# A change to a kernel

A Trainium2 kernel in raw Bass. Each change is traced through the code before it is run; then its result is given, and at the end why.

## The inputs

From the reference program:

~~~python
D_MODEL = 1024
BATCH = 1
SEQ = 256
DEPTH = 2
N_HEADS = 16
HEAD_DIM = D_MODEL // N_HEADS
ROPE_THETA = 10000.0
N_MIXERS = 2
DN_ALPHA = (2 * DEPTH) ** 0.25
DN_BETA = (8 * DEPTH) ** -0.25
LN_EPS = 1e-5
NEG = -1e30
FORCE = 1e9
NSA_KV_GROUPS = 4
NSA_HPG = N_HEADS // NSA_KV_GROUPS
NSA_KV_DIM = NSA_KV_GROUPS * HEAD_DIM
NSA_CMP_LEN = 32
NSA_CMP_STRIDE = 16
NSA_CMP_HIDDEN = 256
NSA_SEL_BLOCK = 64
NSA_SEL_TOPN = 16
NSA_WINDOW = 512
NSA_QB = 64
NSA_IN_DIM = D_MODEL + 6 * NSA_KV_DIM + 3 * N_HEADS
MOBA_BLOCK = 256
MOBA_TOPK = 3
MOBA_QB = 16
MOBA_IN_DIM = 3 * D_MODEL
N_EXPERTS = 16
N_GROUPS = 4
EXPERTS_PER_GROUP = N_EXPERTS // N_GROUPS
TOP_K = 2
D_EXPERT = 512
N_NSA_LAYERS = (DEPTH + 1) // 2
N_MOBA_LAYERS = DEPTH // 2
kernel_name = 'nsa_moba_interleaved_grouped_moe_deepnorm'
~~~

## The kernel

This version passes the check below. Parts that the changes do not touch are left out, as marked.

~~~python
from collections import namedtuple
from contextlib import ExitStack
import numpy as np
import concourse.bass as bass
from concourse import mybir
F32 = mybir.dt.float32
F32R = mybir.dt.float32r
BF16 = mybir.dt.bfloat16
I32 = mybir.dt.int32
ALU = mybir.AluOpType
ACT = mybir.ActivationFunctionType
AX = mybir.AxisListType
P = 128
D, S = 1024, 256
T = S // P
KJ = D // P
H, DH = 16, 64
G, HPG = 4, 4
UNIT = 512
# ... lines 20 to 22 left out
CL, CS = 32, 16
NC = (S - CL) // CS + 1
CH = 256
E, EG = 16, 4
# ... lines 27 to 34 left out
CONST = {}
# ... lines 36 to 42 left out
def constants():
    c = np.zeros((P, NCONST), np.float32)
    def put(name, a):
        at, n = CONST[name]
# ... lines 47 to 60 left out
    tiles = lambda a: a.reshape(T, P, -1).transpose(1, 0, 2)
# ... lines 62 to 77 left out
def build(nc, x, consts, w_in0, w_out0, cmp_kw1, cmp_kw2, cmp_vw1, cmp_vw2, cmp_kpos, cmp_vpos,
          w_in1, w_out1, router_w, router_b, w_gate, w_up, w_down, ln_g, ln_b, ln_cols, out):
    ctx = ExitStack()
    with ctx:
        def sb(name, shape, dt=F32):
            return ctx.enter_context(nc.sbuf_tensor(name, shape, dt))
# ... lines 84 to 90 left out
        for n in range(SLOT):
            with ExitStack() as room:
                if n:
                    room.enter_context(nc.sbuf_tensor(f"below_slot{n}", [P, n, KJ * UNIT], F32))
                slot_r.append(room.enter_context(nc.sbuf_tensor(f"slot{n}_r", [P, KJ * UNIT], F32R)))
        ring = sb("ring", [P, SLOT, KJ * UNIT])
        wh = sb("wh", [P, WBUF, UNIT], F32R)
        wl = sb("wl", [P, WBUF, UNIT], F32R)
        cst = sb("cst", [P, NCONST])
        X = sb("X", [P, T, D])
        xh = sb("xh", [P, KJ, S], F32R)
        xl = sb("xl", [P, KJ, S], F32R)
        R2, R2r = sb_twice("R2", [P, T * D])
        R3, R3r = sb_twice("R3", [P, T * D])
        R4, R4r = sb_twice("R4", [P, T * D])
# ... lines 106 to 112 stand in the diff
        cmaskb = sb("cmaskb", [P, T, CS], BF16)
        over = sb("over", [1, 2], I32)
        ps = ctx.enter_context(nc.psum_tensor("ps", [P, 8, 512], F32))
        def const(name):
            at, n = CONST[name]
            return cst[:, at:at + n]
        ident = const("ident")
# ... lines 120 to 137 stand in the diff
        FIRST_HI = [parts(R3r[:, :]) + parts(R4r[:, 0:D]) + parts(R56r[:, 5 * D:6 * D]),
                    parts(R2r[:, :]) + parts(R56r[:, 2 * D:3 * D]) + parts(R56r[:, 5 * D:6 * D])]
        Y = R4[:, :].rearrange("p (a c) -> p a c", a=T)
        yT = R3[:, :].rearrange("p (j t) -> p j t", j=KJ)
        Xp = [v[:, :, :].rearrange("p j t -> p (j t)").rearrange("p (a j c) -> p a j c", a=T, j=KJ) for v in (xh, xl)]
# ... lines 143 to 151 stand in the diff
        raw = R2[:, :].rearrange("p (a g u c) -> p a g u c", a=T, g=2 * G, u=2)
        hg = R4[:, D:D + CH]
        hgT = R4[:, D + 256:D + 384].rearrange("p (k c) -> p k c", k=2)
        w2 = R4[:, D + 512:D + 768].rearrange("p (w k c) -> p w k c", w=2, k=2)
        kcT = R4[:, D + 768:D + 832]
        Pc = R4[:, D:D + 512]
        vblk = R4[:, D + 512:D + 768].rearrange("p (u c) -> p u c", u=2)
        vcols = R3[:, D + 256:D + 768].rearrange("p (k u c) -> p k u c", k=2, u=2)
        PTc = R3[:, D + 256:D + 768].rearrange("p (u t) -> p u t", u=2)
        kca = R3[:, D:D + 64]
        kcb = R3[:, D + 64:D + 128]
        kcr = R3[:, D + 128:D + 256]
# ... lines 164 to 166 left out
        gate_w = wh[:, 0:WBUF:2].rearrange("p b (j k c) -> p b j k c", j=KJ // 2, k=2)
        gate_T = R3[:, D + 768:D + 1024]
        both = R4[:, D + 832:D + 896]
        Y_BANK, LOGITS = [4, 5, 6, 5], [4, 7]
        Pm = wh[:, 0].rearrange("p (a e c) -> p a e c", a=T, e=4)
        GP = R4[:, 3 * FE:4 * FE].rearrange("p (a e c) -> p a e c", a=T, e=4)
        PmT = wl[:, 2].rearrange("p (b a c) -> p b a c", b=2, a=T)
# ... lines 174 to 182 stand in the diff
        half = tiny(T)
        rstd = tiny(T)
        less = tiny(1)
        rb = tiny(E)
        sc = tiny(T * E).rearrange("p (a e) -> p a e", a=T)
        bs = tiny(T * E).rearrange("p (a e) -> p a e", a=T)
        cg = tiny(T * E * EG)
        ch = tiny(E)
        rank = tiny(T * E)
        sel2 = tiny(E)
        gs = tiny(EG)
# ... lines 194 to 210 left out
        cmpw_used = sem("cmpw_used")
        wo_hi, wo_lo = sem("wo_hi"), sem("wo_lo")
        bconst, blank = sem("bconst"), sem("blank")
        out_done = sem("out_done")
        round_over = sem("round_over")
        dve_step, pool_step = sem("dve_step"), sem("pool_step")
        LS = namedtuple("LS", "xt xh xt_sb proj rope_mul roped copied tr tr_copied s_done mx exp coef scaled "
# ... lines 218 to 225 stand in the diff
        c_scored, c_less, c_exp, c_scaled, c_t, c_t_sb = (sem(f"cmp_{n}") for n in "scored less exp scaled t t_sb".split())
        LN = namedtuple("LN", "stats rstd x_ready")
        N = LN(*(sem(f"ln_{n}") for n in LN._fields))
        def ready(k, t, w):
            return 2 * (k * T + t) + w + 1
        RT = namedtuple("RT", "scaled stats y_sb grw xt xt_sb logits fixed score sel pos hot table over xp xl ln_in")
        R = RT(*(sem(f"route_{n}") for n in RT._fields))
        rbase = [RT(*[0] * len(RT._fields)), RT(scaled=1, stats=4, y_sb=4, grw=1, xt=4, xt_sb=4, logits=T, fixed=T, score=T, sel=T, pos=T, hot=1, table=1, over=1,
                                               xp=2 * T, xl=2 * T, ln_in=32)]
# ... lines 235 to 272 left out
        def wait_consumed(eng, what):
# ... lines 274 to 279 left out
            elif n in OUT:
                l, w = divmod(OUT.index(n), 2)
                eng.wait_ge(L.mix, base[l].mix + T + w + 1)
            elif n in U0:
                l = U0.index(n)
                eng.wait_ge(L.proj, base[l].proj + T)
# ... lines 286 to 291 left out
        def wait_buffer(eng, c):
# ... lines 293 to 295 left out
            if c == GATES:
                eng.wait_ge(L.proj, 11)
                return
            l, v, j = (0, c // KJ, c % KJ) if c < GATES else (1, (c - GATES - 1) // KJ, (c - GATES - 1) % KJ)
            if j == KJ - 1:
                eng.wait_ge(L.proj, base[l].proj + 2 * (v + 2))
            else:
                eng.wait_ge(w_used, (4 * l + v) * (KJ - 1) + j + 1)
        def ropes(l, n):
# ... lines 305 to 319 stand in the diff
            n = sum(WO_AT[:m])
            return [(n, WO[n])] if l == 0 and WO_AT[m] else []
        block = ctx.enter_context(nc.Block())
        @block.sync
        def _(sp):
            def unit_src(u):
                if u < 5:
                    return w_in0[:, NSA_COLS[u]:NSA_COLS[u] + UNIT]
                if u < 7:
                    return w_out0[:, (u - 5) * UNIT:(u - 4) * UNIT]
# ... lines 330 to 332 left out
            def slot_free(what):
                if BEFORE[AT[what]]:
                    wait_consumed(sp, BEFORE[AT[what]])
                elif SLOT_OF[AT[what]] == SLOT:
                    l = what[1] // (6 * PAIRS)
                    sp.wait_ge(L.mix, base[l].mix + 2 * T)
# ... lines 339 to 376 left out
            def load_ln(k, signal):
                l, s = k // 2, k % 2
                sp.dma_start(lnw[:, 0], ln_g[l, s:s + 1].to_broadcast([P, D])).then_inc(signal, 16)
                sp.dma_start(lnw[:, 1], ln_b[l, s:s + 1].to_broadcast([P, D])).then_inc(signal, 16)
# ... lines 381 to 411 left out
            for l in range(2):
# ... lines 413 to 419 left out
                sp.wait_ge(L.pt, B.pt + ITEMS[l])
# ... lines 421 to 438 left out
            sp.dma_start(out[P:S, 0:UNIT], X[:, 1, 0:UNIT]).then_inc(out_done, 16)
            sp.wait_ge(L.scaled, base[1].scaled + ITEMS[1] + 1)
            sp.dma_start(out[P:S, UNIT:D], X[:, 1, UNIT:D]).then_inc(out_done, 16)
            sp.wait_ge(out_done, 48)
        def bc(ap, axis, n):
            ap = ap.unsqueeze(axis)
            shape = list(ap.shape)
            shape[axis] = n
            return ap.to_broadcast(shape)
        V = [R4[:, 0:D].rearrange("p (a c) -> p a c", a=T), R4[:, :].rearrange("p (a c) -> p a c", a=T)]
        kT = R3[:, :].rearrange("p (j t) -> p j t", t=S)
        @block.tensor
        def _(pe):
            mm, tp = nc.tensor.matmul, nc.tensor.transpose
            def transpose_tile(a, signal, bank, wait):
# ... lines 454 to 462 left out
            def project(l, i):
                B = base[l]
                n = 2 * i
                if n >= 4:
                    if ropes(l, n - 3):
                        pe.wait_ge(L.rope_mul, B.rope_mul + ropes(l, n - 3))
                    if copies(l, n - 3):
                        pe.wait_ge(L.copied, B.copied + copies(l, n - 3))
                for j in range(KJ):
                    c = chunk(U0[l] + i, j)
                    pe.wait_ge(w_lo, c + 1)
                    for a in range(T):
                        to, tok = ps[:, (n + a) % 4, :], slice(a * P, (a + 1) * P)
# ... lines 476 to 478 left out
                        if j == KJ - 1:
                            last.then_inc(L.proj, 1)
                    if j < KJ - 1:
                        last.then_inc(w_used, 1)
            def project_first(l):
                B = base[l]
                for a in range(T):
                    for j in range(KJ):
                        if j % 4 == 0:
                            pe.wait_ge(L.xt_sb, B.xt_sb + 2 * a + j // 4 + 1)
                        if a == 0:
                            pe.wait_ge(first_lo, KJ * l + j + 1)
                        to, tok = ps[:, a, :], slice(a * P, (a + 1) * P)
# ... lines 492 to 494 left out
                        if j == KJ - 1:
                            last.then_inc(L.proj, 1)
                        if a == 0 and j == (6, 4)[l]:
                            transpose_x(l, 1)
            def transpose_x(l, a):
                transpose_tile(a, L.xt, 2 * a, (lambda w: pe.wait_ge(x_in[a], 16)) if l == 0 else
                               (lambda w: pe.wait_ge(N.x_ready, ready(1, a, w))))
            def transpose_roped(l, r):
                B = base[l]
                pe.wait_ge(L.roped, B.roped + r + 1)
                if r >= 2:
                    pe.wait_ge(L.tr_copied, B.tr_copied + r - 1)
                elif l == 0:
                    pe.wait_ge(stat_done, 4)
                narrow = l == 0 and r < 4
                for b in range(2 if narrow else 4):
                    st = stage[r % 2]
                    last = tp(ps[:, 4 + r % 2, b * P:(b + 1) * P], st[:, b * P:(b + 1) * P], ident)
# ... lines 513 to 519 stand in the diff
                    pe.wait_ge(bconst, 3)
# ... lines 521 to 571 stand in the diff
                pe.wait_ge(v_blocks, 1)
                for a in range(2):
                    mm(ps[:, 6 + a, 0:T * P], identb[:, :], bc(cmaskb[:, :, :], 2, H // 2), start=True, stop=False,
                       skip_group_check=True)
                for t in range(T):
                    for jq in range(H // 2):
                        for a in range(2):
                            h, g = slice(64 * a, 64 * a + 64), 2 * (jq // 4) + a
                            at = t * P + jq * CS
                            last = mm(ps[:, 6 + a, at:at + CS], qT[h, jq, t * P:(t + 1) * P], kcT[h, g * CS:(g + 1) * CS],
                                      start=False, stop=True, skip_group_check=True)
                last.then_inc(c_scored, 1)
            def compressed_probs_transposed():
                pe.wait_ge(c_scaled, 1)
                for u in range(2):
                    for t in range(T):
                        at = (t * 2 + u) * P
                        last = tp(ps[:, 7, u * S + t * P:u * S + (t + 1) * P], Pc[:, at:at + P], ident)
                last.then_inc(c_t, 1)
            def attention(l):
                n = ITEMS[l]
                for m in range(n + 3):
                    if m < n:
                        scores(l, m)
                    elif m < n + T:
                        pe.wait_ge(L.exp, base[l].exp + m - 1)
# ... lines 598 to 609 left out
            def mix_out(l, a, w, js):
# ... lines 611 to 614 left out
                for j in js:
                    if a == 0 and w == 0:
                        pe.wait_ge(L.ot_sb, B.ot_sb + j + 1)
                    if a == 0 and j >= pieces and (j == pieces or j % 4 == 0):
                        pe.wait_ge(*landing(("unit", u), j // 4))
                    to, tok = ps[:, 2 * a + w, :], slice(a * P, (a + 1) * P)
# ... lines 621 to 627 left out
                if j == KJ - 1:
                    last.then_inc(L.mix, 1)
# ... lines 630 to 632 left out
            def transpose_y(l, a, w):
# ... lines 634 to 637 left out
                last.then_inc(R.xt, 1)
            def logits(l, a, w):
                pe.wait_ge(R.xt_sb, rbase[l].xt_sb + (2 if a == 0 else 3 + w))
# ... lines 641 to 649 left out
            def count_before(a):
                before, ones = const("before"), const("ones")
                to = ps[:, LOGITS[a], 3 * E:4 * E]
# ... lines 653 to 657 left out
                for b in range(T):
                    last = mm(ps[0:1, 7, 4 * E:5 * E], ones[:, 0:1], sel[:, b], start=False, stop=(b == T - 1),
                              skip_group_check=True)
# ... lines 661 to 668 left out
            def gather_rows(bank, js, n):
                rows = X[:, 1].rearrange("p (c j) -> p j c", j=KJ)
# ... lines 671 to 704 left out
            def from_hidden(rd, slots, order, second=None):
                for n, (k, w) in enumerate(order):
                    if second and n == 4:
                        for to in second:
                            pe.wait_ge(*landing(to, 1))
                    for e in range(2):
                        at = (2 * k + w) * UNIT
# ... lines 712 to 723 left out
            def experts(l):
# ... lines 725 to 727 left out
                for bank in range(4):
                    gather_rows(bank, (2 * bank, 2 * bank + 1), 4 * SLOTS).then_inc(rd.gathered, 1)
# ... lines 730 to 798 left out
            for l in range(2):
# ... lines 800 to 807 left out
                if l == 0:
                    pe.wait_ge(L.copied, B.copied + 2)
# ... lines 810 to 838 left out
                    pe.wait_ge(L.rope_mul, B.rope_mul + ropes(0, 6))
# ... lines 840 to 860 left out
                    last.then_inc(L.proj, 1)
# ... lines 862 to 864 left out
                    tp(ps[:, 7, 256:320], kcr[0:64, :], ident[0:64, 0:64]).then_inc(kct, 1)
# ... lines 866 to 894 left out
                pe.wait_ge(R.scaled, C.scaled + 1)
# ... lines 896 to 908 left out
        def _(act):
            copy = nc.scalar.copy
            def split_hi(u, j):
# ... lines 912 to 915 left out
                copy(wh[:, c % WBUF], in_slot(("unit", u))[:, j * UNIT:(j + 1) * UNIT]).then_inc(w_hi, 1)
            def tr_copy(l, r):
                B = base[l]
                act.wait_ge(L.tr, B.tr + r + 1)
# ... lines 920 to 927 left out
                copy(dst, ps[:, 4 + r % 2, 0:n * P].rearrange("p (b t) -> p b t", b=n)).then_inc(L.tr_copied, 1)
            def copy_rows(rd, xe, bank, js, n):
                copy(xe[:, js.start:js.stop, 0:n], ps[:, bank, :].rearrange("p (j c) -> p j c", c=n)).then_inc(rd.xa, 1)
# ... lines 931 to 968 left out
            for l in range(2):
                B, C = base[l], rbase[l]
                def x_hi(a, ws=range(2)):
                    for w in ws:
                        n = 2 * a + w
                        act.wait_ge(L.xt, B.xt + n + 1)
                        copy(xh[:, 4 * w:4 * w + 4, a * P:(a + 1) * P], ps[:, n, :].rearrange("p (j t) -> p j t", j=4)
                             ).then_inc(L.xh, 1)
                def first_unit_hi(js=range(KJ)):
                    for j in js:
# ... lines 979 to 984 left out
                        copy(FIRST_HI[l][j], in_slot(("unit", U0[l]))[:, j * UNIT:(j + 1) * UNIT]).then_inc(first_hi, 1)
# ... lines 986 to 994 left out
                if l == 0:
                    for i in range(1, 5):
                        for j in range(KJ):
                            split_hi(i, j)
                            if i == 1 and j in (1, 3):
                                n = j // 2
                                act.wait_ge(L.proj, B.proj + n + 1)
                                copy(raw[:, n], bc(ps[:, n, :].rearrange("p (g c) -> p g c", g=2 * G), 2, 2)).then_inc(L.copied, 1)
# ... lines 1003 to 1005 left out
                            if i in (2, 3) and j in (4, 7):
                                n = 2 * (i - 1) + j // 7
                                act.wait_ge(L.proj, B.proj + n + 1)
                                act.wait_ge(L.rope_mul, n - 1)
                                c = 256 * (n // 2 - 1)
                                copy(V[0][:, n % 2, c:c + 256], ps[:, n % 4, 256:512]).then_inc(L.copied, 1)
# ... lines 1012 to 1015 left out
                    copy(gate_w[:, :, :, 0, 0:3 * H], wgt.rearrange("p (b j) c -> p b j c", b=2)).then_inc(w_hi, 1)
# ... lines 1017 to 1019 left out
                    copy(hgT, ps[:, 7, 0:2 * P].rearrange("p (k c) -> p k c", k=2)[:, :, 0:64]).then_inc(hgt_sb, 1)
                    for k in range(2):
                        copy(vcols[:, k].rearrange("p u (i c) -> p u i c", i=4),
                             bc(ps[:, 7, k * P + 64:(k + 1) * P].rearrange("p (u c) -> p u c", u=2), 2, 4)).then_inc(hgt_sb, 1)
                    act.wait_ge(gates_t, 1)
                    copy(gate_T, ps[:, 2, 0:S]).then_inc(gates_t_sb, 1)
                    act.wait_ge(L.proj, B.proj + 11)
                    nc.scalar.activation(gates, ps[:, 2, S:S + 128].rearrange("p (a h) -> p a h", a=T)[:, :, 0:3 * H],
                                         ACT.Sigmoid).then_inc(L.copied, 1)
# ... lines 1029 to 1031 left out
                    copy(kcT, ps[:, 7, 256:320]).then_inc(kct_sb, 1)
                else:
                    def values(c):
                        act.wait_ge(L.proj, B.proj + 9 + c)
                        copy(V[1][:, c % 2, (c // 2) * UNIT:(c // 2 + 1) * UNIT], ps[:, c % 4, :]).then_inc(L.copied, 1)
                    for i in range(1, 6):
                        for j in range(KJ):
                            split_hi(7 + i, j)
                            if i >= 2 and j in (1, 2):
                                tr_copy(1, 2 * (i - 2) + j - 1)
                            if i == 5 and j in (4, 6):
                                values(j // 2 - 2)
                    values(2)
                    values(3)
# ... lines 1046 to 1061 stand in the diff
                        copy(WO_HI[w][j], in_slot(("unit", OUT[w]))[:, j * UNIT:(j + 1) * UNIT]).then_inc(wo_hi, 1)
                    if l == 0 and m == 1:
                        act.wait_ge(c_less, 1)
                        nc.scalar.activation(Pc, Pc, ACT.Exp).then_inc(c_exp, 1)
                def rows_copy(a, w):
                    if (a, w) == (1, 1):
                        act.wait_ge(L.mix, B.mix + 4)
                    else:
                        act.wait_ge(R.stats, C.stats + 2 * a + w + 1)
                    copy(Y[:, a, w * UNIT:(w + 1) * UNIT], ps[:, 2 * a + w, :]).then_inc(R.y_sb, 1)
                def rows_transposed(a, w):
                    n = 2 * a + w
                    act.wait_ge(R.xt, C.xt + n + 1)
                    copy(yT[:, 4 * w:4 * w + 4, a * P:(a + 1) * P], ps[:, Y_BANK[n], :].rearrange("p (j t) -> p j t", j=4)
                         ).then_inc(R.xt_sb, 1)
                def rows_hi(a, w):
                    c = slice(64 * w, 64 * w + 64)
                    act.wait_ge(N.x_ready, ready(2 * l, a, w))
                    if a == 0 and w == 0:
                        act.wait_ge(L.mix, B.mix + 3)
                    copy(Xp[0][:, a, :, c], X[:, a].rearrange("p (c j) -> p j c", j=KJ)[:, :, c]).then_inc(R.xp, 1)
# ... lines 1083 to 1106 left out
                if l == 1:
                    act.wait_ge(R.scaled, C.scaled + 2)
# ... lines 1109 to 1111 left out
        def _(pool):
            tt = nc.gpsimd.tensor_tensor
            steps = [0]
            def step(ins):
                steps[0] += 1
                ins.then_inc(pool_step, 1)
                pool.wait_ge(pool_step, steps[0])
            def rows_lo(l, t):
                for w in range(2):
                    c = slice(64 * w, 64 * w + 64)
                    pool.wait_ge(R.xp, rbase[l].xp + 2 * t + w + 1)
                    tt(Xp[1][:, t, :, c], X[:, t].rearrange("p (c j) -> p j c", j=KJ)[:, :, c],
                       Xp[0][:, t, :, c], ALU.subtract).then_inc(R.xl, 1)
            def weigh(rd, e0, n):
                return tt(GP[:, :, 0:n], Pm[:, :, 0:n], bc(gate[:, :, e0], 3, SLOTS), ALU.mult).then_inc(rd.gp, 1)
# ... lines 1127 to 1142 left out
            step(nc.gpsimd.memset(half, -0.5))
            for l in range(2):
                B, C = base[l], rbase[l]
                for r in range(8):
                    pool.wait_ge(L.rope_mul, B.rope_mul + r + 1)
                    n = 256 if l == 0 and r < 4 else UNIT
                    tt(stage[r % 2][:, 0:n], stage[r % 2][:, 0:n], rope_b[r % 2][:, 0:n], ALU.add).then_inc(L.roped, 1)
                    if l == 0 and r == 7:
                        pool.wait_ge(kc_rope, 1)
                        n = 64
                        tt(kcr[0:n, :].rearrange("p (u c) -> p u c", u=2), bc(kca[0:n, :], 1, 2), bc(kcb[0:n, :], 1, 2),
# ... lines 1154 to 1160 stand in the diff
                           ALU.subtract).then_inc(wo_lo, 1)
                def first_unit_lo(js):
                    for j in js:
                        pool.wait_ge(first_hi, KJ + j + 1)
                        to = in_slot(("unit", U0[1]))[:, j * UNIT:(j + 1) * UNIT]
                        tt(first_lo_at(1, j), to, FIRST_HI[1][j], ALU.subtract).then_inc(first_lo, 1)
                for k in (2 * l, 2 * l + 1):
                    for t in range(T):
# ... lines 1169 to 1172 left out
                        tt(rstd[:, t:t + 1], ve[:, t:t + 1], half[:, t:t + 1], ALU.pow).then_inc(N.rstd, 1)
# ... lines 1174 to 1188 left out
                else:
                    half_row = slice(UNIT, 2 * UNIT)
                    pool.wait_ge(R.ln_in, C.ln_in + 32)
                    pool.wait_ge(R.y_sb, C.y_sb + 5)
                    step(tt(X[:, 1, half_row], X[:, 1, half_row], lnw[:, 0, half_row], ALU.mult))
                    tt(X[:, 1, half_row], X[:, 1, half_row], lnw[:, 1, half_row], ALU.add).then_inc(L.scaled, 1)
        @block.vector
        def _(dve):
            tt, ts, copy = nc.vector.tensor_tensor, nc.vector.tensor_scalar, nc.vector.tensor_copy
            stt = nc.vector.scalar_tensor_tensor
            steps = [0]
            def step(ins):
                steps[0] += 1
                ins.then_inc(dve_step, 1)
                dve.wait_ge(dve_step, steps[0])
            def mask_copies():
                dve.wait_ge(c_in, 16)
                copy(identb[:, :], ident).then_inc(bconst, 1)
                copy(causalb[:, :], const("causal")).then_inc(bconst, 1)
                copy(cmaskb[:, :, :], const("cmask").rearrange("p (t k) -> p t k", t=T)).then_inc(bconst, 1)
            def split_x(l, a, ws=range(2)):
                for w in ws:
                    n = 2 * a + w
                    dve.wait_ge(L.xh, base[l].xh + n + 1)
                    j, t = slice(4 * w, 4 * w + 4), slice(a * P, (a + 1) * P)
                    tt(xl[:, j, t], ps[:, n, :].rearrange("p (j t) -> p j t", j=4), xh[:, j, t], ALU.subtract).then_inc(L.xt_sb, 1)
            def split_lo(u, j):
                c = chunk(u, j)
                dve.wait_ge(w_hi, c + 1)
                tt(wl[:, c % WBUF], in_slot(("unit", u))[:, j * UNIT:(j + 1) * UNIT], wh[:, c % WBUF], ALU.subtract).then_inc(w_lo, 1)
# ... lines 1219 to 1230 left out
            def rope(l, r):
                B = base[l]
                n = ROPE0[l] + r
                dve.wait_ge(L.proj, B.proj + n + 1)
                if r >= 2:
                    dve.wait_ge(L.tr, B.tr + r - 1)
# ... lines 1237 to 1241 left out
                src, to, to_b = ps[:, n % 4, 0:nh * DH], stage[r % 2][:, 0:nh * DH], rope_b[r % 2][:, 0:nh * DH]
                if l == 0 and nh == 8:
                    src = src.rearrange("p (a i c) -> p a i c", a=2, i=4)
                    to, to_b = (v.rearrange("p (i a c) -> p a i c", a=2, i=4) for v in (to, to_b))
                else:
                    src, to, to_b = (v.rearrange("p (h c) -> p h c", h=nh) for v in (src, to, to_b))
                rope_mul(src, to, to_b, cos, sin).then_inc(L.rope_mul, 1)
            def rope_mul(src, to, to_b, cos, sin):
                def like(v, m):
                    for n in src.shape[1:-1]:
                        v = v.unsqueeze(1)
                    return v.to_broadcast(list(src.shape[:-1]) + [m])
                tt(to, src, like(cos, DH), ALU.mult)
                tt(to_b[..., 0:32], src[..., 32:64], like(sin[:, 0:32], 32), ALU.mult)
                return tt(to_b[..., 32:64], src[..., 0:32], like(sin[:, 32:64], 32), ALU.mult)
# ... lines 1257 to 1264 stand in the diff
                scores_ = ps[:, 6:8, 0:T * P].rearrange("p a (k n) -> p a k n", n=CS)
                pairs = lambda v: v.rearrange("p (k a) -> p a k", a=2)
                step(nc.vector.tensor_reduce(pairs(cmax), scores_, AX.X, ALU.max, negate=True))
                tt(Pc.rearrange("p (k a n) -> p a k n", a=2, n=CS), scores_, bc(pairs(cmax), 3, CS), ALU.add
                   ).then_inc(c_less, 1)
            def compressed_scale():
                dve.wait_ge(c_exp, 1)
                p3 = Pc.rearrange("p (h n) -> p h n", n=CS)
                step(nc.vector.tensor_reduce(csum, p3, AX.X, ALU.add))
                step(nc.vector.reciprocal(csum, csum))
                for t in range(T):
                    c = csum[:, t * H:(t + 1) * H].rearrange("p (u i a) -> p u i a", u=2, a=2)
                    last = tt(c, c, gates[:, t, 0:H].rearrange("p (u a i) -> p u i a", u=2, a=2), ALU.mult)
                step(last)
                tt(p3, p3, bc(csum, 2, CS), ALU.mult).then_inc(c_scaled, 1)
            def compressed_copy():
                dve.wait_ge(c_t, 1)
                copy(PTc, ps[:, 7, :].rearrange("p (u t) -> p u t", u=2)).then_inc(c_t_sb, 1)
            def coefficients(l, m):
                B = base[l]
# ... lines 1285 to 1298 stand in the diff
            def ln_stats(k, t):
                step(nc.vector.bn_aggr(mv[:, t], bst[:, t].rearrange("p w s -> p (w s)")))
                ts(ve[:, t:t + 1], mv[:, t, 1:2], EPS, None, ALU.add).then_inc(N.stats, 1)
            def ln_scale(t, w, bank, to=None):
                c = slice(w * UNIT, (w + 1) * UNIT)
                return stt(X[:, t, c] if to is None else to, ps[:, bank + w, :], mv[:, t, 0:1], lnw[:, 0, c], ALU.subtract, ALU.mult)
            def ln_shift(t, w, source=None):
                c = slice(w * UNIT, (w + 1) * UNIT)
                return stt(X[:, t, c], X[:, t, c] if source is None else source, rstd[:, t:t + 1], lnw[:, 1, c], ALU.mult, ALU.add)
            def layer_norm(k, t, bank, ln_in, ln_n, between=None, copied=None):
# ... lines 1309 to 1311 left out
                dve.wait_ge(ln_in, ln_n)
                for w in range(2):
                    if copied is not None:
                        dve.wait_ge(R.y_sb, copied + w + 1)
                    steps[0] += 1
                    ln_scale(t, w, bank, ps[:, bank + w, :] if k % 2 else None).then_inc(dve_step, 1)
                first = steps[0] - 1
                dve.wait_ge(N.rstd, k * T + t + 1)
                for w in range(2):
                    dve.wait_ge(dve_step, first + w)
                    ln_shift(t, w, ps[:, bank + w, :] if k % 2 else None).then_inc(N.x_ready, 1)
            def last_norm(n, C):
# ... lines 1324 to 1330 left out
                stt(less, mv[:, 1, 0:1], -1.0, rstd[:, 1:2], ALU.mult, ALU.mult).then_inc(R.scaled, 1)
                dve.wait_ge(R.ln_in, C.ln_in + 32)
                first = steps[0]
# ... lines 1334 to 1337 left out
                for m, (t, w) in enumerate(((0, 0), (0, 1), (1, 0))):
                    dve.wait_ge(dve_step, first + m + 1)
# ... lines 1340 to 1346 left out
            def choose(C, a):
# ... lines 1348 to 1356 left out
                stt(groups(sel[:, a]), bc(gsel[:, 0:EG], 2, EG), 0.5, s3, ALU.is_lt, ALU.mult).then_inc(R.sel, 1)
# ... lines 1358 to 1371 left out
            def fix_logits(l, a):
# ... lines 1373 to 1378 left out
                stt(bs[:, a], bs[:, a], rstd[:, a:a + 1], folded[:, E:2 * E], ALU.mult, ALU.subtract).then_inc(R.fixed, 1)
# ... lines 1380 to 1387 left out
            def copy_rows(rd, xe, bank, js, n):
                copy(xe[:, js.start:js.stop, 0:n], ps[:, bank, :].rearrange("p (j c) -> p j c", c=n)).then_inc(rd.xe, 1)
            def hidden(rd):
                by_row = lambda v: v.rearrange("p (c k) -> p k c", k=FJ)
                tt(hid.rearrange("p (k c) -> p k c", k=FJ), by_row(sg), by_row(ps[:, 1, :]), ALU.mult).then_inc(rd.h, 1)
            def copy_hidden(rd):
                copy(hT, ps[:, 0, :].rearrange("p (k c) -> p k c", k=FJ)).then_inc(rd.ht_sb, 1)
# ... lines 1395 to 1398 left out
            def rest_y(rd, w):
                stt(Yp[1][w], ps[:, 2 + w, :], slot_gate, Yp[0][w], ALU.mult, ALU.subtract).then_inc(rd.y_lo, 1)
# ... lines 1401 to 1448 left out
            nc.vector.memset(identb[:, :], 0.0).then_inc(blank, 1)
            nc.vector.memset(causalb[:, :], 0.0).then_inc(blank, 1)
            for l in range(2):
                B, C = base[l], rbase[l]
                if l == 0:
                    split_x(0, 0, (0,))
                    for j in range(KJ):
                        dve.wait_ge(first_hi, j + 1)
                        to = in_slot(("unit", U0[0]))[:, j * UNIT:(j + 1) * UNIT]
                        tt(first_lo_at(0, j), to, FIRST_HI[0][j], ALU.subtract).then_inc(first_lo, 1)
# ... lines 1459 to 1474 left out
                    tt(gate_w[:, :, :, 1, 0:3 * H], wgt.rearrange("p (b j) c -> p b j c", b=2), gate_w[:, :, :, 0, 0:3 * H], ALU.subtract).then_inc(w_lo, 1)
# ... lines 1476 to 1485 left out
                    dve.wait_ge(L.copied, 7)
# ... lines 1487 to 1496 left out
                n = ITEMS[l]
                for m in range(n + 4):
                    if m < n:
                        attention_max(l, m)
                    if 1 <= m <= n:
                        coefficients(l, m - 1)
                    if l == 0 and m == 1:
# ... lines 1504 to 1524 stand in the diff
                layer_norm(2 * l, 0, 0, L.ln_in, B.ln_in + 32, copied=C.y_sb)
                half_stats(1, 0, 2, L.mix, B.mix + 3).then_inc(R.stats, 1)
                fix_logits(l, 0)
                choose(C, 0)
                places(C, 0)
                one_hot_tile(0).then_inc(R.hot, 1)
                step(gate_values(C, 0))
# ... lines 1532 to 1534 left out
                dve.wait_ge(L.ln_in, B.ln_in + 32)
                ln_scale(1, 0, 2)
                ln_scale(1, 1, 2).then_inc(R.scaled, 1)
                fix_logits(l, 1)
                choose(C, 1)
                dve.wait_ge(R.scaled, C.scaled + 1)
# ... lines 1541 to 1591 left out
~~~

## The check

Each version is built for the chip and then run in the instruction-level simulator with its race detector on. The run must end, and the outputs must be finite and agree with the reference within bounds. A version can fail by a data race, a semaphore race, a deadlock, NaN or inf, wrong values, a read of memory that it has not written, or a refusal by the build. The simulator fills memory that was never written with NaN and refuses most reads of bytes that still belong to an earlier tile.

## Change 1, to the kernel above

~~~diff
--- before.py
+++ after.py
@@ -106,7 +106,7 @@
         R56, R56r = sb_twice("R56", [P, 6 * D])
         R5, R6 = R56[:, 0:3 * D], R56[:, 3 * D:6 * D]
         extra = R56[:, 2 * D:6 * D]
-        small = sb("small", [P, 832])
+        small = sb("small", [P, 864])
         rw = sb("rw", [P, KJ, E])
         identb = sb("identb", [P, P], BF16)
         causalb = sb("causalb", [P, P], BF16)
@@ -120,18 +120,20 @@
         used = [0]
         def tiny(n):
             used[0] += n
-            assert used[0] <= 832
+            assert used[0] <= 864
             return small[:, used[0] - n:used[0]]
         qT = R2[:, :].rearrange("p (j t) -> p j t", j=KJ)
         OT = [R6[:, 1536 + j * S:1536 + (j + 1) * S] for j in range(6)] + [R5[:, 2560 + j * S:2560 + (j + 1) * S] for j in range(2)]
-        R5r, R6r = R56r[:, 0:3 * D], R56r[:, 3 * D:6 * D]
-        OT_HI = [R6r[:, 1536 + j * S:1536 + (j + 1) * S] for j in range(6)] + [R5r[:, 2560:2560 + S]]
-        OT_LO = [R2r[:, j * S:(j + 1) * S] for j in range(7)]
+        R6r = R56r[:, 3 * D:6 * D]
+        OT_HI = [R6r[:, 1536 + j * S:1536 + (j + 1) * S] for j in range(5)]
+        OT_LO = [R2r[:, j * S:(j + 1) * S] for j in range(5)]
+        OT2_HI = [R6r[:, 1536 + u * 512:2048 + u * 512] for u in range(2)]
+        OT2_LO = [R2r[:, u * 512:(u + 1) * 512] for u in range(2)]
         flat = [v[:, :, :].rearrange("p j t -> p (j t)").rearrange("p (n c) -> p n c", c=UNIT) for v in (xh, xl)]
         WO_HI = [[flat[0][:, 0], flat[0][:, 1], flat[1][:, 0], flat[1][:, 1], wh[:, 0], flat[0][:, 2], flat[0][:, 3]],
                  [flat[1][:, 2], flat[1][:, 3], wh[:, 1], wh[:, 2], wl[:, 0], wl[:, 1], wl[:, 2]]]
-        PIECED = 7
-        WO_AT = [0] * 2 + [1] * 14
+        PIECED = 5
+        WO_AT = [0] * 2 + [1] * 10
         WO = [(w, j) for w in range(2) for j in range(PIECED)]
         OT2 = [R6[:, 1536 + u * 512:2048 + u * 512] for u in range(3)] + [R5[:, 2560:3072]]
         parts = lambda v: [v[:, n * UNIT:(n + 1) * UNIT] for n in range(v.shape[1] // UNIT)]
@@ -143,9 +145,9 @@
         XeT = [v[:, :].rearrange("p (j c) -> p j c", j=KJ) for v in (R2, R3)]
         stage = [R6[:, n * UNIT:(n + 1) * UNIT] for n in range(2)]
         rope_b = [R6[:, (2 + n) * UNIT:(3 + n) * UNIT] for n in range(2)]
-        P0 = R5[:, 2048:2560]
-        P1 = [R5[:, n * 1024:(n + 1) * 1024] for n in range(2)]
-        PTb = [R6[:, 512 * t:512 + 1024 * t].rearrange("p (a b k c) -> p a b k c", a=2, b=2, k=t + 1) for t in range(T)]
+        PR = [R5[:, n * 1024:(n + 1) * 1024] for n in range(2)]
+        PT = [R6[:, 0:1024].rearrange("p (a x) -> p a x", a=2),
+              R56[:, 2 * D:6 * D].rearrange("p (a x) -> p a x", a=2)[:, :, 0:512]]
         wgt = R5[:, 2048:2432].rearrange("p (j c) -> p j c", j=KJ)
         lnw = R5[:, 0:2 * D].rearrange("p (w c) -> p w c", w=2)
         stat_kv = [R5[:, n * 1024:(n + 1) * 1024].rearrange("p (m g n) -> p m g n", m=CL // 2, g=G) for n in range(2)]
@@ -174,9 +176,9 @@
         Yp = [[wh[:, 1 + w] for w in range(2)], [wl[:, w] for w in range(2)]]
         gates = tiny(T * 3 * H).rearrange("p (a h) -> p a h", a=T)
         posT = tiny(2 * 16).rearrange("p (w m) -> p w m", w=2)
-        sums = tiny(12).rearrange("p (m a b) -> p m a b", m=3, a=2)
-        nmax = tiny(8).rearrange("p (m a b) -> p m a b", m=2, a=2)
-        coef = tiny(12).rearrange("p (m a b) -> p m a b", m=3, a=2)
+        sums = tiny(24).rearrange("p (m a s) -> p m a s", m=3, a=2)
+        nmax = tiny(16).rearrange("p (m a s) -> p m a s", m=2, a=2)
+        coef = tiny(24).rearrange("p (m a s) -> p m a s", m=3, a=2)
         bst = tiny(T * 12).rearrange("p (a h s) -> p a h s", a=T, h=2)
         mv = tiny(T * 2).rearrange("p (a s) -> p a s", a=T)
         ve = tiny(T)
@@ -218,8 +220,8 @@
                               "pt pt_sb pv ot_sb mix ln_in")
         L = LS(*(sem(n) for n in LS._fields))
         base = [LS(*[0] * len(LS._fields)),
-                LS(xt=4, xh=4, xt_sb=4, proj=11, rope_mul=8, roped=8, copied=7, tr=8, tr_copied=8, s_done=16, mx=16, exp=16,
-                   coef=16, scaled=16, pt=16, pt_sb=16, pv=16, ot_sb=8, mix=4, ln_in=32)]
+                LS(xt=4, xh=4, xt_sb=4, proj=11, rope_mul=8, roped=8, copied=7, tr=8, tr_copied=8, s_done=12, mx=12, exp=12,
+                   coef=12, scaled=12, pt=12, pt_sb=12, pv=12, ot_sb=8, mix=4, ln_in=32)]
         gates_t, gates_t_sb = sem("gates_t"), sem("gates_t_sb")
         kcvc_t, stat_done, gelu, hg_t, hgt_sb, w2_done, kc_rope, kc_add, kct, kct_sb, v_blocks = (
             sem(n) for n in "kcvc_t stat_done gelu hg_t hgt_sb w2_done kc_rope kc_add kct kct_sb v_blocks".split())
@@ -305,15 +307,17 @@
             return max(0, min(n + 1 - ROPE0[l], ROPED[l]))
         def copies(l, n):
             return min(n + 1, 6) + (n >= 10) if l == 0 else max(0, n + 1 - 8)
-        ITEMS = [H, H // 2]
+        ITEMS = [12, 6]
+        tile_of = lambda m: min(m % 3, 1)
+        keys = lambda m: (tile_of(m) + 1) * P
+        segs = lambda m: UNIT // keys(m)
         def probs(m):
-            t = m % T
-            return (P1[m // 2 % 2] if t else P0).rearrange("p (a b k) -> p a b k", a=2, b=2)
+            return PR[m % 2].rearrange("p (a s k) -> p a s k", a=2, s=segs(m))
         def heads_of(l, m):
-            u = m // T
-            return [u, u] if l == 0 else [2 * u, 2 * u + 1]
-        def out_of(l, u, b):
-            return ps[:, 6 + u % 2, 0:S] if l == 0 else ps[:, 6 + u % 2, b * S:(b + 1) * S]
+            g, r = divmod(m, 3)
+            many = 2 if l == 0 else 4
+            first, n = (many * g, many) if r == 0 else (many * g + many // 2 * (r - 1), many // 2)
+            return range(first, first + n)
         def wo_lo_at(w, j):
             return slot_r[SLOT_OF[AT[("unit", OUT[w])]]][:, j * UNIT:(j + 1) * UNIT]
         def wo_chunk(l, m):
@@ -513,7 +517,7 @@
                 last.then_inc(L.tr, 1)
             def scores(l, m):
                 B = base[l]
-                t, n = m % T, (m % T + 1) * P
+                t, n, many = tile_of(m), keys(m), segs(m)
                 if m == 0:
                     pe.wait_ge(L.tr_copied, B.tr_copied + 8)
                     pe.wait_ge(L.copied, B.copied + copies(l, LAST[l] - 1))
@@ -521,51 +525,66 @@
                 if m >= 2:
                     pe.wait_ge(L.exp, B.exp + m - 1)
                 half_ = [slice(64 * a, 64 * a + 64) for a in range(2)]
-                to = [ps[:, 2 * t + a, 0:2 * n].rearrange("p (b k) -> p b k", b=2) for a in range(2)]
+                to = [ps[:, 2 * (m % 2) + a, :].rearrange("p (s k) -> p s k", s=many) for a in range(2)]
                 for a in range(2):
-                    mm(to[a][:, :, t * P:n], identb[:, :], bc(causalb[:, :], 1, 2), start=True, stop=False, skip_group_check=True)
-                if l == 0:
-                    jq = m // T
+                    mm(to[a][:, :, t * P:n], identb[:, :], bc(causalb[:, :], 1, many), start=True, stop=False, skip_group_check=True)
+                for i, jq in enumerate(heads_of(l, m)):
                     for a in range(2):
-                        last = mm(to[a], qT[half_[a], jq, t * P:(t + 1) * P], kT[half_[a], jq // 4:jq // 4 + 3:2, 0:n],
-                                  start=False, stop=True, skip_group_check=True)
-                else:
-                    for b, jq in enumerate(heads_of(l, m)):
-                        for a in range(2):
-                            last = mm(to[a][:, b], qT[half_[a], jq, t * P:(t + 1) * P], kT[half_[a], jq, 0:n],
-                                      start=False, stop=True, skip_group_check=True)
+                        if l == 0:
+                            at, k = to[a][:, 2 * i:2 * i + 2], kT[half_[a], jq // 4:jq // 4 + 3:2, 0:n]
+                        else:
+                            at, k = to[a][:, i], kT[half_[a], jq, 0:n]
+                        last = mm(at, qT[half_[a], jq, t * P:(t + 1) * P], k, start=False, stop=True, skip_group_check=True)
                 last.then_inc(L.s_done, 1)
             def transpose_probs(l, m):
                 B = base[l]
                 pe.wait_ge(L.scaled, B.scaled + m + 1)
                 if m >= 1:
                     pe.wait_ge(L.pt_sb, B.pt_sb + m)
-                p = probs(m)
+                p = PR[m % 2].rearrange("p (a x) -> p a x", a=2)
                 for a in range(2):
-                    for b in range(2):
-                        for k in range(m % T + 1):
-                            at = (b * (m % T + 1) + k) * P
-                            last = tp(ps[:, 4 + a, at:at + P], p[:, a, b, k * P:(k + 1) * P], ident)
+                    for x in range(4):
+                        last = tp(ps[:, 4 + a, x * P:(x + 1) * P], p[:, a, x * P:(x + 1) * P], ident)
                 last.then_inc(L.pt, 1)
             def times_v(l, m):
                 B = base[l]
-                u, t = divmod(m, T)
+                g, r = divmod(m, 3)
                 pe.wait_ge(L.pt_sb, B.pt_sb + m + 1)
-                if t == 0 and u >= 2:
-                    pe.wait_ge(L.ot_sb, B.ot_sb + u - 1)
+                if r == 0 and g >= 2 - l:
+                    pe.wait_ge(L.ot_sb, B.ot_sb + (4 if l else 2 * (g - 1)))
                 if m == 0 and l == 0:
                     pe.wait_ge(c_less, 1)
-                for b, jq in enumerate(heads_of(l, m)):
-                    for k in range(t + 1):
-                        for a in range(2):
-                            c = (256 * b + 64 * (2 * (jq // 4) + a)) if l == 0 else 128 * jq + 64 * a
-                            last = mm(out_of(l, u, b)[64 * a:64 * a + 64, t * P:(t + 1) * P], V[l][:, k, c:c + DH],
-                                      PTb[t][:, a, b, k], start=(t == 0 and b == 0), stop=False, skip_group_check=True)
-                if l == 0 and t:
-                    pe.wait_ge(c_t_sb, 1)
-                    rows = slice(32 * (u % 4), 32 * (u % 4) + 32)
-                    last = mm(out_of(0, u, 0), vblk[rows, u // 4, :], PTc[rows, u // 4, :], start=False, stop=True,
-                              skip_group_check=True)
+                pt = PT[m % 2]
+                half_ = [slice(64 * a, 64 * a + 64) for a in range(2)]
+                if l == 0:
+                    jq = 2 * g + max(r - 1, 0)
+                    bank = ps[:, 6 + g % 2, :].rearrange("p (i t) -> p i t", i=2)
+                    value = lambda k, b, a: V[0][:, k, 256 * b + 64 * (2 * (jq // 4) + a):256 * b + 64 * (2 * (jq // 4) + a) + DH]
+                    for b in range(2):
+                        for k in range(min(r, 1) + 1):
+                            for a in range(2):
+                                if r == 0:
+                                    p, at = pt[:, a].rearrange("p (i b c) -> p i b c", i=2, b=2)[:, :, b], bank[half_[a], :, 0:P]
+                                else:
+                                    p, at = pt[:, a, (2 * b + k) * P:(2 * b + k + 1) * P], bank[half_[a], r - 1, P:S]
+                                last = mm(at, value(k, b, a), p, start=(r == 0 and b == 0), stop=False, skip_group_check=True)
+                    if r:
+                        pe.wait_ge(c_t_sb, 1)
+                        if r == 2:
+                            pe.wait_ge(L.pv, B.pv + m)
+                        rows = slice(32 * (jq % 4), 32 * (jq % 4) + 32)
+                        last = mm(bank[:, r - 1, :], vblk[rows, jq // 4, :], PTc[rows, jq // 4, :], start=False, stop=True,
+                                  skip_group_check=True)
+                else:
+                    for i, jq in enumerate(heads_of(1, m)):
+                        for k in range(min(r, 1) + 1):
+                            for a in range(2):
+                                if r == 0:
+                                    p, at = pt[:, a, i * P:(i + 1) * P], ps[half_[a], 6 + i // 2, i % 2 * S:i % 2 * S + P]
+                                else:
+                                    p, at = pt[:, a, (2 * i + k) * P:(2 * i + k + 1) * P], ps[half_[a], 5 + r, i * S + P:(i + 1) * S]
+                                last = mm(at, V[1][:, k, 128 * jq + 64 * a:128 * jq + 64 * a + DH], p,
+                                          start=(r == 0 and i % 2 == 0), stop=False, skip_group_check=True)
                 last.then_inc(L.pv, 1)
             def compressed_scores():
                 pe.wait_ge(kct_sb, 1)
@@ -1046,16 +1065,14 @@
                 n = ITEMS[l]
                 for m in range(n):
                     act.wait_ge(L.mx, B.mx + m + 1)
-                    if m >= 2 and m % T == 0:
+                    if m >= 2:
                         act.wait_ge(L.pt, B.pt + m - 1)
-                    if m >= 4 and m % T:
-                        act.wait_ge(L.pt, B.pt + m - 3)
-                    k = (m % T + 1) * P
+                    k = keys(m)
                     for a in range(2):
-                        for b in range(2):
-                            last = nc.scalar.activation(probs(m)[:, a, b], ps[:, 2 * (m % T) + a, b * k:(b + 1) * k], ACT.Exp,
-                                                        bias=nmax[:, m % 2, a, b:b + 1],
-                                                        accum_out=sums[:, m % 3, a, b:b + 1])
+                        for x in range(segs(m)):
+                            last = nc.scalar.activation(probs(m)[:, a, x], ps[:, 2 * (m % 2) + a, x * k:(x + 1) * k], ACT.Exp,
+                                                        bias=nmax[:, m % 2, a, x:x + 1],
+                                                        accum_out=sums[:, m % 3, a, x:x + 1])
                     last.then_inc(L.exp, 1)
                     for _, (w, j) in wo_chunk(l, m):
                         act.wait_ge(*landing(("unit", OUT[w]), j // 4))
@@ -1154,7 +1171,7 @@
                            ALU.add).then_inc(kc_add, 1)
                 for m in range(ITEMS[l]):
                     pool.wait_ge(L.coef, B.coef + m + 1)
-                    tt(probs(m), probs(m), bc(coef[:, m % 3], 3, (m % T + 1) * P), ALU.mult).then_inc(L.scaled, 1)
+                    tt(probs(m), probs(m), bc(coef[:, m % 3, :, 0:segs(m)], 3, keys(m)), ALU.mult).then_inc(L.scaled, 1)
                     for n, (w, j) in wo_chunk(l, m):
                         pool.wait_ge(wo_hi, n + 1)
                         tt(wo_lo_at(w, j), in_slot(("unit", OUT[w]))[:, j * UNIT:(j + 1) * UNIT], WO_HI[w][j],
@@ -1257,8 +1274,9 @@
             def attention_max(l, m):
                 B = base[l]
                 dve.wait_ge(L.s_done, B.s_done + m + 1)
-                k = (m % T + 1) * P
-                nc.vector.tensor_reduce(nmax[:, m % 2], ps[:, 2 * (m % T):2 * (m % T) + 2, 0:2 * k].rearrange("p a (b k) -> p a b k", b=2),
+                n = segs(m)
+                nc.vector.tensor_reduce(nmax[:, m % 2, :, 0:n],
+                                        ps[:, 2 * (m % 2):2 * (m % 2) + 2, :].rearrange("p a (s k) -> p a s k", s=n),
                                         AX.X, ALU.max, negate=True).then_inc(L.mx, 1)
             def compressed_less_max():
                 dve.wait_ge(c_scored, 1)
@@ -1285,14 +1303,31 @@
                 dve.wait_ge(L.exp, B.exp + m + 1)
                 if m >= 3:
                     dve.wait_ge(L.scaled, B.scaled + m - 2)
-                c = coef[:, m % 3]
-                last = nc.vector.reciprocal(c, sums[:, m % 3])
+                c = coef[:, m % 3, :, 0:segs(m)]
+                last = nc.vector.reciprocal(c, sums[:, m % 3, :, 0:segs(m)])
                 if l == 0:
                     step(last)
-                    jq, t = divmod(m, T)
-                    g = gates[:, t, H:3 * H].rearrange("p (b u a i) -> p u i a b", b=2, u=2, a=2)
-                    last = tt(c, c, g[:, jq // 4, jq % 4], ALU.mult)
+                    heads = heads_of(0, m)
+                    g = gates[:, tile_of(m), H:3 * H].rearrange("p (b u a i) -> p u a i b", b=2, u=2, a=2)
+                    c4 = c.rearrange("p a (i b) -> p a i b", b=2)
+                    last = tt(c4, c4, g[:, heads[0] // 4, :, heads[0] % 4:heads[0] % 4 + len(heads)], ALU.mult)
                 last.then_inc(L.coef, 1)
+            def collect(l, m):
+                B = base[l]
+                g, r = divmod(m, 3)
+                if r == 0 or (l == 0 and r == 1):
+                    return
+                u, bank = (g, 6 + g % 2) if l == 0 else (2 * g + r - 1, 5 + r)
+                dve.wait_ge(L.pv, B.pv + m + 1)
+                if l == 0 and u < 2:
+                    step(copy(OT2_HI[u], ps[:, bank, :]))
+                    tt(OT2_LO[u], ps[:, bank, :], OT2_HI[u], ALU.subtract).then_inc(L.ot_sb, 2)
+                elif l == 0 and u == 2:
+                    step(copy(OT_HI[4], ps[:, bank, 0:S]))
+                    tt(OT_LO[4], ps[:, bank, 0:S], OT_HI[4], ALU.subtract).then_inc(L.ot_sb, 1)
+                    copy(OT[5], ps[:, bank, S:2 * S]).then_inc(L.ot_sb, 1)
+                else:
+                    copy(OT2[u], ps[:, bank, :]).then_inc(L.ot_sb, 2)
             def half_stats(t, w, bank, signal, n):
                 dve.wait_ge(signal, n)
                 return nc.vector.bn_stats(bst[:, t, w, :], ps[:, bank + w, :])
@@ -1504,21 +1539,13 @@
                         compressed_less_max()
                     if 2 <= m < n + 2:
                         dve.wait_ge(L.pt, B.pt + m - 1)
-                        copy(PTb[m % T].rearrange("p a b k c -> p a (b k c)"), ps[:, 4:6, 0:2 * P * (m % T + 1)]).then_inc(L.pt_sb, 1)
+                        copy(PT[m % 2], ps[:, 4:6, :]).then_inc(L.pt_sb, 1)
                     if l == 0 and m == 2:
                         compressed_scale()
                     if l == 0 and m == 3:
                         compressed_copy()
-                    if m >= 4 and m % T:
-                        dve.wait_ge(L.pv, B.pv + m - 3)
-                        u = (m - 4) // T
-                        if l == 0 and u < 7:
-                            step(copy(OT_HI[u], ps[:, 6 + u % 2, 0:S]))
-                            tt(OT_LO[u], ps[:, 6 + u % 2, 0:S], OT_HI[u], ALU.subtract).then_inc(L.ot_sb, 1)
-                        elif l == 0:
-                            copy(OT[u], ps[:, 6 + u % 2, 0:S]).then_inc(L.ot_sb, 1)
-                        else:
-                            copy(OT2[u], ps[:, 6 + u % 2, :]).then_inc(L.ot_sb, 2)
+                    if m >= 4:
+                        collect(l, m - 4)
                 half_stats(0, 0, 0, L.mix, B.mix + 1).then_inc(R.stats, 1)
                 half_stats(0, 1, 0, L.mix, B.mix + 2).then_inc(R.stats, 1)
                 dve.wait_ge(R.stats, C.stats + 2)
~~~

### Trace

1. Hunks in order.
 - `small` grows from 832 to 864 floats, and the assert follows.
 - `OT_HI`/`OT_LO` shrink to 5 entries; `OT2_HI`/`OT2_LO` (2 of 512 columns, float32r) are added; `R5r` goes; `PIECED` is 5, `WO_AT` has 12 entries.
 - `P0`, `P1`, `PTb` become `PR` (R5 columns 0-2047) and `PT`.
 - `sums`, `nmax`, `coef` double.
 - `base[1]` uses 12 where it had 16.
 - `ITEMS` is [12, 6]; `tile_of`, `keys`, `segs`, `heads_of` are new.
 - PE: `scores` (banks 0-3), `transpose_probs` (4, 5), `times_v` (6, 7).
 - ACT exp, Pool multiply, DVE max, coefficients, `collect`, and the `PT` copy.

2. Small space: sums +12, nmax +8, coef +12 is 32 floats, equal to 864-832. Growth is 128 bytes per partition; the total cannot be formed from the printed lines. Closed.

3. Item shape. m%3 = 0 gives tile 0, keys 128, segs 4; r = 1 or 2 gives tile 1, keys 256, segs 2. For l=0, r=0 yields heads 2g, 2g+1; r=1 yields [2g]; r=2 yields [2g+1]. With g 0..3 this covers jq 0..7. For l=1, many=4: r=0 gives 4g..4g+3, r=1 gives 4g, 4g+1, r=2 gives 4g+2, 4g+3; g is 0..1. Coverage is complete.

4. `WO_AT`: 2 + 10 = 12 entries, ten chunks, and `WO` has 2×5 = 10. `wo_chunk` indexes m up to 11. Good. `WO_HI` still has 7 targets per w; chunks 5 and 6 are not pre-split. `mix_out` uses `pieces`, whose definition is left out, as are lines 621 to 627. Its visible wait `j == pieces or j % 4 == 0` uses a landing of `j // 4`; with pieces 5, j = 5 waits on landing half 1. With KJ = 8, j = 5..7 are plain fp32 products needing `OT[5..7]`. `OT[5]` is R6 2816-3071, `OT[6..7]` R5 2560-3071. `collect` writes `OT[5]` for u=2 and `OT2[3]` = R5 2560-3071 for u=3. Consistent.

5. Register layout of the high parts: `OT2_HI[u]` covers R6r 1536+512u, which is `OT_HI[2u]` and `OT_HI[2u+1]`; u=0,1 gives j 0..3, and `OT_HI[4]` at 2560 follows. `OT2_LO` matches `OT_LO` in R2r 0..1023, and `OT_LO[4]` is 1024..1279.
 R2 also holds `qT` (j*256). Does an `OT_LO` write overtake a `qT` read? Group 0's `OT2_LO[0]` overwrites `qT` j=0,1 after L.pv reaches 3 (item 2). Scores of items 0..2, the only readers of jq 0 and 1, precede that on PE, whose matmuls complete in program order as the Trainium skill's TensorE page states. `compressed_scores`, however, reads every `qT[h, jq]`. `times_v` of m=0 waits on `c_less`, which follows `c_scored`, so pv≥3 implies those reads ended. `OT_LO[4]` overwrites j=4, read by items 6 and 7 in group 2, and it is written after item 8's pv. Closed. In layer 1 only `OT2` is written, with no low parts.

6. `PR` and `PT` memory. `PR[0]` is R5 0-1023, `PR[1]` 1024-2047. `PT[0]` is R6 0-1023, i.e. R56 3072-4095. `PT[1]` is R56 from 2D, width 4096, split `a` x 2048, first 512: R56 2048-2559 and 4096-4607. In R6 terms the second block is 1024-1535. R6's `OT` begins at 1536. R5 2048-2559 was the old `P0`; `OT[6]` starts at 2560. No overlap.
 `wgt` is R5 2048-2431, read by ACT and DVE into `gate_w` before the layer-0 attention; the first write of `PT[1]` is by DVE at m=3, after DVE's own `gate_w` subtraction, itself after the ACT copy through `w_hi`. `stage` and `rope_b` are R6 0-2047: `PT[0]` overwrites `stage`, whose last reader is the PE transpose before `tr_copied` 8, waited on by `scores` m=0; `rope_b` was read by Pool before `roped` 8. `PR` overlaps `stat_kv` in R5 0-2047, used before via `stat_done` and cmp work; the old `P1` covered exactly those columns, but the old first write there was item 1, while `P0` was item 0. Now item 0 writes `PR[0]` (R5 0-1023). Was something in R5 0-1023 still live at item 0's exp? `lnw` is R5 0-2047, loaded by sync when `sp.wait_ge(L.pt, B.pt + ITEMS[l])`. For layer 1 the previous LN's reads of `lnw` end long before: x_ready gates transposition and projections. For layer 0, `stat_kv` readers feed the compressed MLP; `scores` waits `copied` 7-ish, and the gates copy follows `L.proj` 11. Products of `stat_kv` feed `hg_t`, `gelu`, and on ACT `hgt_sb` precedes the attention loop; ACT's `kcT` copy precedes too. Item 1's exp followed the same chain one item on.

7. `lnw` load against `PR`: sync waits `L.pt` ≥ base + ITEMS: all transposes have read `PR`. But `PT[1]` lies at R5 2048+, outside `lnw`. Closed. base[1] values: s_done..pv 12; ot_sb: groups u=0 and 1 inc 2 each, u=2 incs 1+1, u=3 incs 2, total 8, as in base. `scaled` base 12: layer 1 waits `base[1].scaled + ITEMS[1] + 1`, = 19, produced by 12+6 plus the Pool tail. Consistent.

8. Scores banks: `2*(m%2)+a`. Item m≥2 waits `L.exp ≥ m-1`, so exp of item m-2 is done, and exp follows `L.mx`, so the max has also read. Bias `nmax[:, m%2]`: max m overwrites slot after s_done m, which implies exp m-2 done. `sums[m%3]`: ACT's exp m overwrites sums of m-3; exp m waits mx m, and DVE issues max m after coefficients(m-2), so coefficients m-3 is older on DVE. The reciprocal of m-3 is not merely older: at l=0 `step` waits for it. At l=1 there is no step, but exp(m) waits `L.mx` m and also `L.pt` m-1, i.e. transposes of m-2, which needs coef m-2. Closed. Its slot-reuse wait in `coefficients` is `scaled ≥ m-2`, item m-3. Correct.

9. Score operands. r=0, `to[a]` is [128, 4, 128]; mask mm covers `[:, :, 0:128]` = the whole bank with start=True, `bc(causalb, 1, 4)`. For r=1/2 the mask covers `[:, :, 128:256]` on both segments; start clears the whole bank's bits, per the Trainium skill's PSUM page, so the first score over columns 0-127 overwrites and later columns add. For l=0 the target is segments 2i, 2i+1 with k `kT[.., jq//4:jq//4+3:2, 0:n]` = two entries. Segment order is (i, b). In layer 1, segment i. Good. Row tiles: a=0 and a=1 use SBUF rows 0-63 and 64-127, and banks 2(m%2)+a are different, so no row-tile collision.

10. `transpose_probs`: `PR` flat `a x`, each x a 128-column block; block index for r=0 is segment, for r=1/2 is 2s+k. Into bank 4+a. `pt_sb ≥ m` guards the overwrite. Exp writes `probs(m)` after `L.pt ≥ m-1`: item m-2's reads done. `copy(PT[m % 2], ps[:, 4:6, :])`: at loop m with 2≤m<n+2 the item is m-2, whose parity equals m's; waits `L.pt ≥ m-1`. Good. Shape [128,2,512] both.
 Does the `PT` copy of item j wait for `times_v` j-2? On DVE, loop m copies item m-2 and then collects item m-4. For the copy of item j at loop j+2, `times_v` j-2 must be finished. The old waits had `L.pv ≥ m-3` only at odd m; PTb[t] was rewritten every two items. Now `collect` waits only after r==2 (or l=1 r=1). What orders copy j after `times_v` j-2? The copy waits `L.pt ≥ j+1`, the transposes of j. PE order in `attention` (lines 598-609 partly left out): loop m: scores(m), then presumably transposes of m-2 and `times_v` of m-3. With `n + 3` trips the last trip n+2 gives `times_v(n-1)`, so `times_v` lags 3 and transposes lag 2. Transposes of j at trip j+2 precede `times_v(j-1)` in that trip and follow `times_v(j-2)` of trip j+1. So in-order PE completion gives that pv of j-2 precedes pt of j if the order is so; even if `times_v` came first in the trip it would also hold. The race detector sees semaphore increments from PE in order. Closed.

11. `times_v` banks at l=0: `6 + g%2`, viewed [128, i 2, t 256]. r=0, b=0 k=0: start=True on out `bank[half_a, :, 0:128]`, a=0 rows 0-63, a=1 rows 64-127: different quadrants, so each clears only its own. The moving operand `pt[:, a]` (i b c)[:, :, b] is [128, 2, 128], output [64, 2, 128]. b=1 adds. r=1: `start` is False; columns 128-255 have clear bits, so k=0, b=0 overwrites and the rest add. Head index for r=1 jq=2g, r=2 jq=2g+1; bank[:, r-1]. V column is 256b + 64(2(jq//4)+a), and since r=0 uses jq=2g, both heads of a pair share jq//4. Same as before.
 Compressed term: `rows = 32*(jq%4)`, `vblk[rows, jq//4]`, output `bank[:, r-1, :]` all 256 columns. At r=2 the wait `L.pv ≥ B.pv + m` asks for item m-1's pv: item r=1's last matmul increments it, and it precedes on PE. Why the wait: the vblk row tile differs between jq%4 values, writing one bank. Within an item, prior full-row matmuls lead into a 32-row tile.

12. Is that row-tile hazard covered? The skill's PSUM page warns of different row tiles into one bank at once. For r=1 the compressed matmul sits on rows 32*(jq%4) and the following writes to the same bank are item r=2's full-K matmuls, using every row group. Full 128-row matmuls occupy all row groups, so those between the two 32-row ones separate them. The explicit wait covers r=2 as well, before its compressed product. In the old code the items of one u had one such matmul. Closed; the wait is satisfiable, because pv m comes from an already issued item.

13. Bank reuse: l=0 at r=0, g≥2 waits `ot_sb ≥ 2(g-1)`: g=2 → 2, group 0 collected; g=3 → 4, group 1. Collect of group 0 happens at DVE loop m=6 (item 2). PE `times_v(6)` needs pt_sb 7, DVE loop 8, which is after. No cycle. l=1: r=0 and g≥1 waits `B.ot_sb + 4`: items r=1 (u=0) and r=2 (u=1) of group 0 give 2+2. DVE collects item 2 at loop 6; `times_v(3)` waits for that. Does DVE loop 6 need `times_v(3)`? At loop m=6 (n=6): m<n false, coefficients(5), copy item 4 waiting `L.pt ≥ 5`, collect item 2 waiting pv 3. PE: transposes(4) at trip 6 and `times_v(3)` at trip 6. If transposes(4) precede `times_v(3)` within the trip, pt 5 is reached: transposes(4) needs scaled 5, pt_sb 4 (DVE loop 5). Then DVE copies item 4, collects item 2, ot_sb reaches 4, and PE goes on. If `times_v(3)` came first, PE waits ot_sb for DVE loop 6, which waits pt 5 behind it: deadlock. The order is in left-out lines 598-609.

14. Evidence for that order: visible `elif m < n + T: pe.wait_ge(L.exp, base + m - 1)` after scores. At m=n this waits exp ≥ n-1, the wait `scores` would give; it is a replacement ahead of other work. In the old code, l=0, `times_v(4)` waited ot_sb ≥ 1, from DVE loop 5 (item 1), which needed pt 4, i.e. transposes(3) at trip 5; `times_v(4)` was at trip 7, so it tells nothing. Layer 1's wait is tight, and the author wrote `2 - l` purposely. The lag itself needs care: could `times_v(m-3)` and transposes(m-2) be ordered otherwise? The natural order follows `transpose_probs(l, m-2)` at m≥2, then `times_v(l, m-3)`: `times_v(m-3)` waits pt_sb m-2, and transposes(m-2) also wait pt_sb ≥ m-2, so transposing first keeps DVE fed. The order cannot be settled from printed lines, but is the likelier one.

15. DVE side at l=0: `c_less` wait at `times_v(0)`, trip 3; DVE `compressed_less_max` at loop m=1, scores needed `c_scored`, position left out. `c_t_sb` is needed at `times_v(1)` (trip 4) and comes from DVE loop 3, `compressed_copy`, waiting `c_t`. `compressed_scores` writes banks 6, 7 before attention output; `compressed_probs_transposed` writes bank 7 and `PTc` reads it at DVE loop 3. First `times_v` into bank 7 is now item 3 (g=1), trip 6, formerly u=1, item 2. Item 1's `c_t_sb` wait precedes it on PE. The bank 6 writes of item 0 wait `c_less`, after DVE read banks 6:8. Compressed scale needs `c_exp`, from ACT at m==1. Closed.
 `Pc` is R4 1024-1535 and `V[0]` R4 0-1023: apart.

16. l=1 `times_v`. r=0: i 0..3 write `ps[half, 6+i//2, (i%2)*256 : +128]` with start for i%2==0; i=1 finds clear bits and overwrites. r=1: bank 6, r=2: bank 7, columns i*256+128. heads 4g+i and 4g+2(r-1)+i agree. V column 128*jq+64a. `collect` u=2g+r-1, bank 5+r; `OT2[u]` 0..3 ascending. At DVE loop m=5 item 1 is collected from bank 6 while PE may write bank 7 or, at `times_v(3)`, bank 6 after ot_sb 4. Reading bank 6 waits pv 2, after which only bank 7 is written until item 3. Safe. For l=0, collecting at item r=2 reads bank 6+g%2 after its last product; PE moves to the other bank. r=0 of l=0 leaves columns 128-255 unread. Safe.
 l=0's first layer-1 PV overwrite of banks 6/7 follows the mixed projection. Loop length n+4 with collect(m-4) ends at item n-1.

17. Float32r writes: `step(copy(OT2_HI[u], ps))` rounds to F32R view, the `OT2_LO` subtract reads it as input, as `OT_HI` did. The step waits the copy. Both aliased names share memory with F32 `R6` and `R2`. `OT2_HI[0]` spans R6 1536-2047, formerly `rope_b[1]` memory, last read by Pool before roped 8. `mix_out` reads `OT_HI[j]` slices of the same bytes, under the `ot_sb ≥ j+1` wait; inc 2 per pair means j=0 waits 1, met at 2 after `OT2_LO`. For u=2 the j=4 inc of 1 brings ot_sb to 5, then `OT[5]` to 6. Good.

18. Coefs: g is [128, u, i, a, b]-shaped after `p u a i b` ordering: `g[:, u, :, i0:i0+len]` gives [p, a, i, b], same as c4 [p, a, i, b]. For r=0, heads[0]%4 is 0 or 2, len 2. `c.rearrange("p a (i b)")` on a sliced c: for 2 segs i=1. Pool's `bc(coef[:, m%3, :, 0:segs], 3, keys)` is [p, 2, segs, keys], matching `probs`. DVE max input is [p, 2, n, k], output [p, 2, n]. Legal. The deferred `lambda` `value` uses jq of the same call.

19. Other consumers of changed names: `R5r`, `P0`, `P1`, `PTb`, `out_of` do not occur in printed lines besides the removed ones. Unprinted lines 339-438 may use ITEMS or `PIECED`.

20. Weighing. Memory reuse, PSUM bits, counts and shapes all close. The riskiest new access is layer 1's `times_v(3)` overwriting banks 6 and 7, closed by `pe.wait_ge(L.ot_sb, B.ot_sb + (4 if l else 2 * (g - 1)))`; its only exposure is a deadlock if the left-out PE loop put `times_v` before the transposes. The forecast is a pass.

Verdict before the run: it passes the check (chance of passing: 77 in 100).

### Result

The version passed the check. It also gave the right result on a Trainium2 chip.

## Why change 1 passed

A near version failed with a data race:

~~~text
PsumBankConflict: PSUM bank conflict (core 0): PE WRITE(ps) and the earlier PE WRITE(ps) both use PSUM bank 6, partitions 0-31, and nothing orders them: the earlier instruction is PE instruction #470 and engine PE is only synchronized with PE instructions through #461. PSUM collision: two Tensor Engine matmuls from different row tiles (stationary operands at SBUF partitions 0 and 32, tiling mode 32x128) write the same PSUM bank quadrant (partitions 0-127 and 0-127) without ordering. The PE array runs different row tiles of one tiling mode concurrently; on trn2 this is NRT error 1004 (PSUM_COLLISION) at 4 or more fp32 columns per matmul and silently wrong sums at 1-2 columns.
[cut]
~~~

From that version to this one:

~~~diff
--- before.py
+++ after.py
@@ -571,4 +571,6 @@
                     if r:
                         pe.wait_ge(c_t_sb, 1)
+                        if r == 2:
+                            pe.wait_ge(L.pv, B.pv + m)
                         rows = slice(32 * (jq % 4), 32 * (jq % 4) + 32)
                         last = mm(bank[:, r - 1, :], vblk[rows, jq // 4, :], PTc[rows, jq // 4, :], start=False, stop=True,
~~~

The tightest place is the compressed-branch product at layer 0. `mm(bank[:, r - 1, :], vblk[rows, jq // 4, :], PTc[rows, jq // 4, :], ...)` has its operands on 32 partitions starting at `32 * (jq % 4)`, so consecutive heads use different row tiles. In the old code consecutive heads alternated banks through `6 + u % 2`. Now both heads of a pair share bank `6 + g % 2`, so items r=1 and r=2 send two row tiles to one bank: partitions 0 and 32 when g is 0.

`if r == 2: pe.wait_ge(L.pv, B.pv + m)` keeps this right. The last product of item m-1 is that compressed matmul and carries `L.pv`, so the wait holds the second product until the first has completed.

The near version lacks only these two lines. Its message names row tiles at partitions 0 and 32, bank 6 and missing order between PE writes; that fits g=0, items 1 and 2 (likely, since the message does not name the source lines). The rule is in the message and on the Trainium skill's PSUM page: different row tiles may not access one bank at the same time, and software must order them. The 64-row score products also use different row tiles, but go to separate banks `2 * (m % 2) + a`.

The trace in hindsight. The forecast was right. Step 11 quoted the deciding wait and showed that it can be met, but gave its reason only loosely. Step 12 is false for this checker: "Full 128-row matmuls occupy all row groups, so those between the two 32-row ones separate them." In the near version those same full-row products stand between the two compressed ones, and the checker still reports the pair as unordered; the `L.pv` wait is what orders them. Step 20 names another access as riskiest. Two slips do not affect the outcome: step 1 calls `heads_of` new, though the diff rewrites an existing function, and step 18 first gives `g` the shape [128, u, i, a, b], while `p u a i b` makes it [128, u, a, i, b], the order on which its conclusion rests. Steps 13 and 14 rest on left-out lines for the order of transposes and `times_v` in a trip; the completed run settles that no deadlock arises there.

To carry over. When a regrouping puts matmuls whose operands start at different 32-row partitions into one PSUM bank, look for a semaphore wait between those writes; full-row matmuls issued between them did not count as order for this checker.
